# A change to a kernel

A Trainium2 kernel in raw Bass. Each change is traced through the code before it is run; then its result is given, and at the end why.

## The inputs

From the reference program:

~~~python
D_MODEL = 1024
BATCH = 1
SEQ = 512
DEPTH = 1
SSM_EXPAND = 2
SSM_D_INNER = SSM_EXPAND * D_MODEL
SSM_HEAD_DIM = 64
SSM_N_HEADS = SSM_D_INNER // SSM_HEAD_DIM
SSM_N_GROUPS = 4
SSM_D_STATE = 128
SSM_CONV = 4
SSM_CHUNK = 128
SSM_CONV_DIM = SSM_D_INNER + 2 * SSM_N_GROUPS * SSM_D_STATE
ATT_HEAD_DIM = 128
ATT_HEADS_PER_GROUP = 4
ATT_PATTERNS = ((128, 1), (512, 4), (2048, 16))
ATT_N_HEADS = ATT_HEADS_PER_GROUP * len(ATT_PATTERNS)
ATT_QKV_DIM = 3 * ATT_N_HEADS * ATT_HEAD_DIM
ATT_OUT_DIM = ATT_HEADS_PER_GROUP * ATT_HEAD_DIM
ATT_BLOCK = 128
ROPE_THETA = 10000.0
N_BRANCH = 2
D_FF = -(-8 * D_MODEL // (3 * 256)) * 256
IN_PROJ_SIZES = (SSM_D_INNER, SSM_CONV_DIM, SSM_N_HEADS, ATT_QKV_DIM, N_BRANCH * D_MODEL)
IN_PROJ_DIM = sum(IN_PROJ_SIZES)
EPS = 1e-6
DEPTH_2 = 2
N_A_LAYERS = DEPTH_2 // 2
N_B_LAYERS = DEPTH_2 - N_A_LAYERS
A_HEADS = 8
A_HEAD_DIM = D_MODEL // A_HEADS // 2
B_HEADS = 16
B_HEAD_DIM = D_MODEL // B_HEADS
D_FF_2 = 2816
def setup_inputs(seed=0):
    out = dict(first_inputs(seed))
    for name, value in second_inputs(seed + 1).items():
        if name != "x":
            out[name + "_2"] = value
    return out
def setup_inputs(seed=0):
    import zlib
    import numpy as np
    out = dict(_drawn_inputs(seed))
    spreads = {}
    factors = {'b_gate': 8.0,
     'conv_b': 3.439,
     'a_lam_q1_2': 3.432,
     'a_lam_k1_2': 2.911,
     'b_f_2': 21.8,
     'b_norm_pre_2': 4.758}
    for name, (base, spread) in spreads.items():
        noise = np.random.default_rng([zlib.crc32(name.encode()), seed]).standard_normal(out[name].shape)
        drawn = base * np.exp(spread * noise) if base else spread * noise
        out[name] = __import__('jax').numpy.asarray(drawn.astype(out[name].dtype))
    for name, factor in factors.items():
        out[name] = (out[name] * factor).astype(out[name].dtype)
    return out
~~~

## The kernel

This version passes the check below. Parts that the changes do not touch are left out, as marked.

~~~python
import math
from contextlib import ExitStack
import numpy as np
import concourse.bass as bass
from concourse import mybir
F32 = mybir.dt.float32
F32R = mybir.dt.float32r
BF16 = mybir.dt.bfloat16
ACT = mybir.ActivationFunctionType
ALU = mybir.AluOpType
AX = mybir.AxisListType
P = 128
S = 512
NB = S // P
D = 1024
DC = D // P
PANEL = 256
SLAB = 2
# ... lines 19 to 24 left out
DI, HD, NG, NS, KCONV = 2048, 64, 4, 128, 4
NH = DI // HD
HG = NH // NG
GW = DI // NG
XBC = DI + 2 * NG * NS
AH, AG = 4, 3
ADIM = 128
QKV0 = DI + XBC + NH
GATE0 = QKV0 + 3 * AH * AG * ADIM
DFF = 2816
FT = DFF // P
FP = DFF // PANEL
H2 = 8
PAIRS = 4
BH = 16
# ... lines 40 to 50 left out
K512, K1024, K2816 = ((SLAB,) * (k // P // SLAB) for k in (GW, D, DFF))
# ... lines 52 to 70 left out
PAN, SLB, SPLIT, NPAN = {}, {}, {}, {}
_p = _s = 0
for _k, _n, _c in STREAM:
    PAN[_k], SLB[_k], SPLIT[_k], NPAN[_k] = _p, _s, _c, _n
# ... lines 75 to 81 left out
    if (key, panel) in TWINS:
        return SLB[key] + 2 * k
    if (key, panel) in SECOND:
# ... lines 85 to 88 left out
def half(key, panel, n):
# ... lines 90 to 151 left out
NEXT, BRANCHES, UNSCALED = (3, 5, 7, 9), (2, 4, 6, 8, 10), (1, 3, 5, 7, 9)
SPREADS = [k for k in range(11) if k not in BRANCHES]
# ... lines 154 to 167 left out
def order2(names):
# ... lines 169 to 171 left out
    for j in range(PAIRS):
# ... lines 173 to 177 left out
        for u in range(8 * j, 8 * j + 8):
# ... lines 179 to 188 left out
            done = (u - 5) // NB
# ... lines 190 to 206 left out
def build(nc, I, out):
    ctx = ExitStack()
    with ctx:
# ... lines 210 to 222 left out
        TOP = nc.sbuf_usable_end // 64 * 64
# ... lines 224 to 231 left out
        ones = r.put("ones", [P, P])
        tri = r.put("tri", [P, P])
# ... lines 234 to 237 left out
        rstd_bc = r.put("rstd_bc", [P, S])
# ... lines 239 to 245 left out
        dtv = r.put("dtv", [P, 3, NH])
        bfv = r.put("bfv", [P, BH])
# ... lines 248 to 250 left out
        XT_AT = TOP - 16 * KB
        XT = Region(XT_AT, TOP).put("XT", [P, DC, S])
# ... lines 253 to 281 left out
        gain = r.put("gain", [P, 2, GW])
# ... lines 283 to 288 left out
        dx, da, de, dr, dz, dz2, dq, ddec = [r.put(n, [P, NB, NH]) for n in ("dx", "da", "de", "dr", "dz", "dz2", "dq", "ddec")]
        dacs, dt_rows = r.put("dacs", [NH, S]), r.put("dt_rows", [NH, S])
# ... lines 291 to 319 left out
        fu = r.put("fu", [P, 4, S + 2])
        facc = r.put("facc", [P, 4, S])
        fg = r.put("fg", [P, 2, S])
# ... lines 323 to 325 left out
        opB_hi = r.put("opB_hi", [P, DC, S], F32R)
        opB_lo = r.put("opB_lo", [P, DC, S], F32R)
        tbias = Region(A0, A0 + 16 * KB).put("tbias", [P, H2, S])
        q2 = [r.put(f"q2_{j}", [P, 2, S]) for j in range(2)]
        k2 = [r.put(f"k2_{j}", [P, 2, S]) for j in range(2)]
        v2 = [r.put(f"v2_{j}", [P, NB, PANEL]) for j in range(2)]
# ... lines 332 to 342 left out
        fx, fa, fe, fr, fz, fz2, fq = [r.put(n, [P, NB, BH]) for n in ("fx", "fa", "fe", "fr", "fz", "fz2", "fq")]
        fc, f_rows = r.put("fc", [BH, S]), r.put("f_rows", [BH, S])
        PS = ctx.enter_context(nc.psum_tensor("PS", [P, 4, S], F32))
        AUX = ctx.enter_context(nc.psum_tensor("AUX", [P, 4, S], F32))
# ... lines 347 to 351 left out
        slab_done = sem("slab_done")
        first_half_done = sem("first_half_done")
        evicted = sem("evicted")
# ... lines 355 to 358 left out
        bc_done, bc_ready = sem("bc_done"), sem("bc_ready")
# ... lines 360 to 363 left out
        sp_act, sp_step = sem("sp_act"), sem("sp_step")
# ... lines 365 to 377 left out
        fgate, fprod, hid_high, hid_ready = (sem(n) for n in ("fgate", "fprod", "hid_high", "hid_ready"))
        fconv_t0, fconv_tap = sem("fconv_t0"), sem("fconv_tap")
# ... lines 380 to 397 left out
        def source(key, panel, i):
# ... lines 399 to 402 left out
            if name in ("C", "B", "xs", "z"):
                first = {"C": DI + DI + NG * NS, "B": DI + DI, "xs": DI + GW * (a or 0), "z": GW * (a or 0)}[name]
# ... lines 405 to 407 left out
            if name in ("q1", "k1", "v1"):
                part = ("q1", "k1", "v1").index(name)
# ... lines 410 to 428 left out
        def psum_fm(key, panel, m):
            return PS[:, 2 * ((PAN[key] + panel) % 2) + m, :]
# ... lines 431 to 438 left out
        def _(sp):
            def load_x(n):
                sp.dma_start(XT[:, 2 * n:2 * n + 2, :], xT.rearrange("(c p) t -> p c t", p=P)[:, 2 * n:2 * n + 2, :]).then_inc(x_in[n], 16)
            def fetch_slab(key, panel, k, i):
                w, c0, col, n = source(key, panel, i)
                c0, chunks = c0 + sum(SPLIT[key][:k]), SPLIT[key][k]
# ... lines 445 to 455 left out
            for key, n, _ in STREAM:
                first = 0
                if (key, 0) in SECOND:
                    continue
                if (key, 0) in TWINS:
# ... lines 461 to 464 left out
                    first = 2 if twin[0] == key else 1
# ... lines 466 to 494 left out
        def _(pe):
# ... lines 496 to 519 left out
            def twin_mm(key, norm):
                a, b = (key, 0), TWINS[key, 0]
                wait(pe, evicted, 2 * (PAN[a[0]] + 1) - 2)
                wait(pe, evicted, 2 * PAN[key])
                total = sum(SPLIT[key])
                ready, base = FIRST_USE[key]
                order = [(t, c) for c in range(total - 2) for t in (a, b)] + [(a, total - 2), (a, total - 1), (b, total - 2), (b, total - 1)]
                for t, c in order:
                    s = slab_no(*t, c // SLAB)
                    if c % SLAB == 0:
                        pe.wait_ge(slab_split, s + 1)
                    if t == a:
                        pe.wait_ge(ready, base + c + 1)
# ... lines 533 to 539 stand in the diff
                hi, lo = operand(key)
                p = PAN[key] + panel
                nk = len(SPLIT[key])
                s = place(key, panel, k, i)
                if k == 0:
                    wait(pe, evicted, 2 * (p + 2 * i) - 2)
                    if name == "so" and panel == 0:
                        pe.wait_ge(aux0_read, USE0[("Cp", 4 * key[1] + 3)] + 1)
                    if name == "ao" and panel == 0:
                        pe.wait_ge(o1_ready, 16)
                wait(pe, slab_split, s + 2 * nk * i + 1)
                wh, wl = whi[s % SPL], wlo[s % SPL]
                c0 = sum(SPLIT[key][:k])
                total = sum(SPLIT[key])
                for c in range(SPLIT[key][k]):
                    if panel == 0 and key in FIRST_USE:
                        ready, base = FIRST_USE[key]
                        pe.wait_ge(ready, base + c0 + c + 1)
                    last = chunk(key, panel, s, c, c0 + c, total)
                last.then_inc(slab_done, 1)
# ... lines 560 to 562 left out
            LAST_FOUR = 4
            def last_panel(key):
                panel, nk = 3, len(SPLIT[key])
                hi, lo = operand(key)
                first = nk - LAST_FOUR
                for k in range(first):
                    slab(key, panel, k)
                if first == 0:
                    wait(pe, evicted, 2 * (PAN[key] + panel) - 2)
# ... lines 572 to 586 left out
            def sum_squares(k):
                if k == 0:
                    pe.wait_ge(first_in, 16 * N_FIRST)
                if k in NEXT:
                    pe.wait_ge(next_sum, NEXT.index(k) + 1)
                else:
                    pe.wait_ge(acc_ready, ADDED0[k] + (DC - 1 if k in BRANCHES else DC))
                for t in range(NB):
                    last = nc.tensor.matmul(AUX[:, 3, t:t + 1], acc[:, t * P:(t + 1) * P], ones[:, 0:1], start=t == 0, stop=k not in BRANCHES,
                                            skip_group_check=True)
                if k in BRANCHES:
                    pe.wait_ge(sq_ready, SQUARES0[k] + DC)
                    for t in range(NB):
                        last = nc.tensor.matmul(AUX[:, 3, t:t + 1], sq[:, 1, t * P:(t + 1) * P], ones[:, 0:1], start=False, stop=True,
                                                skip_group_check=True)
                last.then_inc(ss_done, 1)
# ... lines 603 to 605 left out
            def spread(k):
                pe.wait_ge(rstd_ready, k + 1)
                for t in range(NB):
                    last = nc.tensor.matmul(AUX[:, 3, t * P:(t + 1) * P], rstd_col[:, t:t + 1].broadcast_to([P, P]), ident[:], start=True, stop=True)
                last.then_inc(bc_done, 1)
            def branch_norm(k):
                sum_squares(k)
                keep_warm(WARM_FACTORS)
                spread(k)
# ... lines 615 to 629 stand in the diff
                if panels > 2:
                    with pe.Fori(2, panels // 2) as i:
                        panel_mm(key, 0, i)
                        panel_mm(key, 1, i)
            def bias_line(h):
                if h == 0:
                    pe.wait_ge(relw_ready, 3)
                    pe.wait_ge(bc_ready, 1)
# ... lines 638 to 650 left out
            def narrow_transposes(key, rows, width):
                pe.wait_ge(evicted, 2 * (PAN[key] + 1))
# ... lines 653 to 661 left out
            pe.wait_ge(sp_step, 15)
# ... lines 663 to 783 left out
            def attention(names, fox):
                u_base = 32 * fox
                def scores(u):
                    tile, qb = u // NB, u % NB
                    j, hh = tile // 2, tile % 2
                    width, q0 = (qb + 1) * P, qb * P
# ... lines 790 to 794 left out
                    for e in range(2):
                        rows = slice(64 * e, 64 * e + 64)
# ... lines 797 to 802 left out
                tiles = 8 * fox
                for tok in order2(names):
# ... lines 805 to 818 left out
                    elif kind in "TV":
# ... lines 820 to 822 left out
                        if kind == "T":
                            wait(pe, oT_ready, tiles)
# ... lines 825 to 836 left out
                        elif kind == "V":
                            pe.wait_ge(pT2_act, U + 1)
                            if qb == 0 and hh == 0:
                                pe.wait_ge(evicted, 2 * (PAN[(names[2], j)] + 1))
                            if fox:
                                pe.wait_ge(pT2_dve, u + 1)
                                for e in range(2):
                                    for b in range(qb + 1):
                                        last = nc.tensor.matmul(AUX[:, 2, e * 64:e * 64 + 64], pT[:, e, b, :],
                                                                v2[j % 2][:, b, hh * P + e * 64:hh * P + e * 64 + 64], start=b == 0, stop=b == qb)
                            else:
                                wait(pe, o2_read, u)
                                for b in range(qb + 1):
                                    last = nc.tensor.matmul(AUX[:, 3, 0:P], pT[:, u % 2, b, :], v2[j % 2][:, b, hh * P:(hh + 1) * P],
                                                            start=b == 0, stop=b == qb)
# ... lines 852 to 858 stand in the diff
            panel_mm("awo", 2)
            last_panel("awo")
            branch_norm(4)
            after_norm(("fin", 0), 5, 2 * FP)
            for n in range(3):
                panel_mm(("fout", 0), n)
            last_panel(("fout", 0))
            branch_norm(6)
# ... lines 867 to 885 stand in the diff
                slab("bwo", n, 3)
            panel_mm("bwo", 2)
            last_panel("bwo")
            branch_norm(8)
            after_norm(("fin", 1), 9, 2 * FP)
            for n in range(3):
                panel_mm(("fout", 1), n)
            last_panel(("fout", 1))
            branch_norm(10)
        @block.scalar
        def _(act):
            A = nc.scalar.activation
            def col(name, n):
                return vec[:, COL[name] + n:COL[name] + n + 1] if isinstance(n, int) else vec[:, bass.ds(COL[name] + n, 1)]
# ... lines 900 to 906 left out
                load(dtv[:, 0:2, :].rearrange("p a n -> p (a n)"), bass.AP(tensor=I["dtv"].tensor, offset=0, ap=[[0, P], [1, 2 * NH]]), const_in)
                load(bfv[:], bass.AP(tensor=I["bfv"].tensor, offset=0, ap=[[0, P], [1, BH]]), const_in)
# ... lines 909 to 914 left out
            def high(dst, src, gain):
                A(dst, src, ACT.Copy, scale=gain).then_inc(op_hi, 1)
            def norm(k):
                act.wait_ge(ss_done, k + 1)
                A(std[:], AUX[:, 3, 0:NB], ACT.Sqrt, bias=EPS, scale=1.0 / D).then_inc(std_ready, 1)
# ... lines 920 to 935 left out
            def conv_panel(key, panel, q0):
                for m in range(2):
# ... lines 938 to 942 left out
                    A(cacc[:, q % 2, :], cu[:, q % 2, KCONV - 1:KCONV - 1 + S], ACT.Identity, bias=col("conv_b", tile),
                      scale=col("conv_w", 24 * (KCONV - 1) + tile)).then_inc(conv_t0, 1)
# ... lines 945 to 987 left out
            def silu_gate(g, panel):
# ... lines 989 to 992 left out
                for t in range(NB):
                    A(zbuf[:, t, panel * PANEL:(panel + 1) * PANEL], psum_tm(key, panel)[:, t, :], ACT.Silu,
                      scale=rstd_col[:, t:t + 1]).then_inc(z_ready, 1)
            def scan_step(tok):
# ... lines 997 to 1005 left out
                elif kind == "A":
# ... lines 1007 to 1009 left out
                    for h in range(HG):
                        A(M[:, u % 2, h, :], acs_row[:, u % 2, h, :], ACT.Relu, bias=tokc[:, c, 1, g * HG + h:g * HG + h + 1],
                          scale=-1.0).then_inc(decay_step, 1)
# ... lines 1013 to 1053 left out
            for tok in ATT1:
# ... lines 1055 to 1065 left out
                if kind == "S":
# ... lines 1067 to 1069 left out
                    A(prob[:, 0:2 * W1].rearrange("p (g k) -> p g k", g=2), AUX[:, 0:2, 0:W1], ACT.Exp, bias=astat[:, u % 2, 2:3],
                      scale=ADIM ** -0.5, accum_out=astat[:, u % 2, 3:4]).then_inc(exp1, 1)
                    A(prob[:, 2 * W1:2 * W1 + W0], AUX[:, 2, 0:W0], ACT.Exp, bias=astat[:, u % 2, 2:3],
                      scale=ADIM ** -0.5, accum_out=astat[:, u % 2, 4:5]).then_inc(exp1, 1)
# ... lines 1074 to 1081 left out
                elif kind == "X":
                    act.wait_ge(ot1_done, u + 1)
                    A(o1_hi[:, h, qb * P:(qb + 1) * P], AUX[:, 3, 0:P], ACT.Copy).then_inc(o1_high, 1)
# ... lines 1085 to 1087 left out
            for c in range(DC):
                act.wait_ge(mix_sum, c + 1)
                A(mix_hi[:, c, :], mixed[:, c, :], ACT.Copy).then_inc(mix_high, 1)
            for c in range(DC):
                act.wait_ge(evicted, 2 * PAN["mix"] + c + 1)
# ... lines 1093 to 1095 left out
            def ffn1_body(i):
                for m in range(2):
                    act.wait_ge(evicted, 2 * PAN["ffn1"] + 4 * i + m + 1)
                    A(fg[:, m, :], facc[:, m, :], ACT.Silu).then_inc(fgate, 1)
                for m in range(2):
                    act.wait_ge(fprod, 2 * i + m + 1)
                    A(hid_hi[:, bass.ds(2 * i + m, 1), :], facc[:, 2 + m:3 + m, :], ACT.Copy).then_inc(hid_high, 1)
# ... lines 1103 to 1105 left out
            for c in range(DC):
                act.wait_ge(evicted, 2 * PAN["down1"] + c + 1)
                squares(XT[:, c, :], 2, c)
            norm(2)
            def prepare(k, dst, name, first, src_ready):
                for c in range(DC):
                    act.wait_ge(res_ready, src_ready + c + 1)
                    high(dst[:, c, :], XT[:, c, :], col(name, first + c))
                    A(next_squares[:, :, c], XT[:, c, :], ACT.Square).then_inc(next_sq, 1)
            def branch_squares(key, k):
                for c in range(DC - 1):
                    act.wait_ge(evicted, 2 * PAN[key] + c + 1)
                    squares(branch[:, c, :], k, c)
                act.wait_ge(slab_done, slab_end(key, 3))
                squares(PS[:, 2 * ((PAN[key] + 3) % 2) + 1, :], k, DC - 1)
                norm(k)
            def fin(l, k):
                def body(i, first):
                    n0 = 44 * l
                    for half in range(2):
# ... lines 1126 to 1137 stand in the diff
                act.wait_ge(first_scaled, UNSCALED.index(k) + 1)
                with act.Fori(0, FP) as i:
                    body(i, False)
            def softmax_units(names, fox):
                for tok in order2(names):
                    kind, u = tok[0], tok[1]
                    if kind in ("slab", "epi"):
# ... lines 1145 to 1147 left out
                    width = (qb + 1) * P
# ... lines 1149 to 1157 left out
                    elif kind == "T":
# ... lines 1159 to 1165 left out
                        A(dst, AUX[:, 2, 0:width].rearrange("p (b q) -> p b q", q=P), ACT.Copy).then_inc(pT2_act, 1)
# ... lines 1167 to 1170 left out
                    elif kind == "Y":
                        act.wait_ge(o2_stat, NB * (u + 1))
                        A(ostat[:, u % 2, NB:2 * NB], ostat[:, u % 2, 0:NB], ACT.Sqrt, bias=SUB_EPS, scale=1.0 / P).then_inc(o2_std, 1)
                    elif kind == "X":
                        act.wait_ge(ot2_done, 8 * fox + u + 1)
                        A(oT[:, u, :], AUX[:, 2 + fox, :], ACT.Copy, scale=1.0 if fox else subg[:, 0:1]).then_inc(oT_ready, 1)
                    elif kind == "O":
                        act.wait_ge(slab_done, slab_end((names[2], PAIRS - 1), 0))
                        act.wait_ge(oT_ready, 8 * fox + u + 1)
                        A(opA_hi[:, u, :], oT[:, u, :], ACT.Copy).then_inc(op_hi, 1)
# ... lines 1181 to 1186 left out
            act.wait_ge(evicted, 2 * PAN["down1"] + DC)
            act.wait_ge(hid_ready, FT)
            act.wait_ge(bias_out, 16)
            load(tbias[:], bass.AP(tensor=bias_dram.tensor, offset=P - 1, ap=[[LINE - 1, P], [P * LINE, H2], [1, S]]), tbias_in)
            norm(3)
            softmax_units(("q2", "k2", "v2"), 0)
            branch_squares("awo", 4)
            prepare(5, opA_hi, "ffn_norm_pre_2", 0, DC)
            norm(5)
            fin(0, 5)
            branch_squares(("fout", 0), 6)
# ... lines 1198 to 1205 stand in the diff
            act.wait_ge(ccol_ready, 1)
            load(c_dram, fc[:], c_out)
            A(ccol[:].rearrange("p t h -> p (t h)"), AUX[:, 3, 0:NB * BH], ACT.Copy).then_inc(ccol_ready, 1)
            act.wait_ge(c_out, 16)
            load_negc(0)
            softmax_units(("q3", "k3", "v3"), 1)
            branch_squares("bwo", 8)
# ... lines 1213 to 1217 left out
        def _(dve):
            V = nc.vector
            def col(name, n):
                return vec[:, COL[name] + n:COL[name] + n + 1] if isinstance(n, int) else vec[:, bass.ds(COL[name] + n, 1)]
            V.memset(rstd_bc[:], 1.0).then_inc(warm_ready, 1)
            dve.wait_ge(first_in, 16 * N_FIRST)
            n_op = [0]
            def low(dst, src, gain, high_part):
                n_op[0] += 1
                dve.wait_ge(op_hi, n_op[0])
                if gain is None:
                    V.tensor_tensor(dst, src, high_part.bitcast(F32), ALU.subtract).then_inc(op_ready, 1)
                else:
                    V.scalar_tensor_tensor(dst, src, gain, high_part.bitcast(F32), ALU.mult, ALU.subtract).then_inc(op_ready, 1)
            def add_squares(k, c):
# ... lines 1233 to 1236 left out
                else:
                    dve.wait_ge(acc_ready, ADDED0[k] + c)
                    V.tensor_tensor(acc[:], acc[:], sq[:, c % 2, :], ALU.add).then_inc(acc_ready, 1)
            def sum_next_squares(k):
# ... lines 1241 to 1271 stand in the diff
                add_squares(0, c)
            dve.wait_ge(const_in, 16 * N_CONST)
            V.tensor_copy(relw[:], relb[:].unsqueeze(2).broadcast_to([BUCKETS, H2, P])).then_inc(relw_ready, 1)
            V.tensor_copy(mask1[:], mask_in[:]).then_inc(relw_ready, 1)
            V.tensor_copy(ident_bf[:], ident[:]).then_inc(relw_ready, 1)
            norm(0)
# ... lines 1278 to 1280 left out
            def done(key, panel, i=0):
                dve.wait_ge(slab_done, place(key, panel, len(SPLIT[key]) - 1, i) + 1 + 2 * len(SPLIT[key]) * i)
            def conv_panel(key, panel, q0):
                done(key, panel)
                for m in range(2):
                    wait(dve, conv_t0, q0 + m - 1)
                    wait(dve, conv_tap, 3 * q0 + m - 1 if q0 else 0)
                    V.tensor_tensor(cu[:, m, KCONV - 1:KCONV - 1 + S], psum_fm(key, panel, m), rstd_bc[:], ALU.mult).then_inc(evicted, 1)
                for j in range(KCONV - 1):
                    for m in range(2):
# ... lines 1291 to 1296 left out
                        V.scalar_tensor_tensor(cacc[:, m, :], cu[:, m, j:j + S], col("conv_w", 24 * j + tile), cacc[:, m, :],
                                               ALU.mult, ALU.add).then_inc(conv_tap, 1)
            conv_panel("C", 0, 0)
            def bias_line(h):
                dve.wait_ge(line_mm, h + 1)
                b = 2 * (h % 2)
                V.tensor_tensor(line[:, h, 0:S], AUX[:, b, :], future[:, 0:S], ALU.add).then_inc(line_ready, 1)
                V.tensor_tensor(line[:, h, S:LINE], AUX[:, b + 1, 0:P], future[:, S:LINE], ALU.add).then_inc(line_ready, 1)
# ... lines 1305 to 1311 left out
            V.tensor_reduce(lams[:, 0:2], lamt[:], AX.X, ALU.add).then_inc(lam_step, 1)
            V.tensor_scalar(subg[:], col("a_subln_2", 0), 1.0 - LAM0, None, ALU.mult).then_inc(lam_step, 1)
            conv_panel("B", 0, 4)
            conv_panel("B", 1, 6)
            def softplus(p, s0, a0):
                a, e, r_, z, z2, q = p
                n = [s0]
                def step(ins):
                    n[0] += 1
                    ins.then_inc(sp_step, 1)
                    dve.wait_ge(sp_step, n[0])
                dve.wait_ge(sp_act, a0 + 2)
                step(V.tensor_scalar(r_[:], e[:], 2.0, None, ALU.add))
                step(V.reciprocal(r_[:], r_[:]))
                step(V.tensor_tensor(z[:], e[:], r_[:], ALU.mult))
                step(V.tensor_tensor(z2[:], z[:], z[:], ALU.mult))
                step(V.tensor_scalar(q[:], z2[:], 1.0 / 15, None, ALU.mult))
                for k in (13, 11, 9, 7, 5, 3):
                    step(V.scalar_tensor_tensor(q[:], q[:], 1.0 / k, z2[:], ALU.add, ALU.mult))
# ... lines 1331 to 1344 stand in the diff
            step(V.scalar_tensor_tensor(dz[:], tokc[:, :, 0, :], -1.0, dtv[:, 2, :].unsqueeze(1).broadcast_to([P, NB, NH]), ALU.mult, ALU.mult))
            dve.wait_ge(cum_done, 1)
            both = AUX[:, 3, 0:2 * NB * NH].rearrange("p (k t h) -> p k t h", k=2, h=NH)
            V.tensor_copy(ddec[:], both[:, 1]).then_inc(dec_ready, 1)
            dve.wait_ge(dec_ready, 1)
            step(V.tensor_tensor(ddec[:], ddec[:], both[:, 0], ALU.subtract))
# ... lines 1351 to 1356 left out
            def spread(ap):
                return ap.unsqueeze(2).broadcast_to([P, HG, HD])
            n_state, n_y = [0], [0]
            def scan_step(tok):
# ... lines 1361 to 1366 left out
                elif kind == "A":
# ... lines 1368 to 1374 left out
                    V.tensor_tensor(heads(xdt[:, u % 2, :]), xs, spread(tokc[:, c, 0, hs]), ALU.mult).then_inc(xdt_ready, 1)
                    if c < NB - 1:
                        V.tensor_tensor(heads(xdd[:, u % 2, :]), xs, spread(tokc[:, c, 2, hs]), ALU.mult).then_inc(xdd_ready, 1)
                    dve.wait_ge(aux1_done, USE1[tok] + 1)
                    V.tensor_tensor(cbm[:, u % 2, :], AUX[:, 1, 0:P], tri[:], ALU.mult).then_inc(aux1_read, 1)
# ... lines 1380 to 1382 left out
                elif kind == "Bp":
# ... lines 1384 to 1398 left out
                    def step(ins):
                        k[0] += 1
                        ins.then_inc(y_step, 1)
                        dve.wait_ge(y_step, k[0])
# ... lines 1403 to 1421 left out
                elif kind == "Cp":
                    dve.wait_ge(y_hi, u + 1)
                    part = slice(c * P, (c + 1) * P)
# ... lines 1425 to 1435 left out
            def rotate_panel(key):
# ... lines 1437 to 1439 left out
                T = 2 * PAN[key]
# ... lines 1441 to 1450 left out
            def values_panel(key, dst, first):
                done(key, 0)
                for t in range(NB):
                    ins = V.tensor_scalar(dst[:, t, first:first + PANEL], psum_tm(key, 0)[:, t, :], rstd_col[:, t:t + 1], None, ALU.mult)
# ... lines 1455 to 1485 left out
            for tok in ATT1:
# ... lines 1487 to 1526 left out
                elif kind == "X":
                    dve.wait_ge(o1_high, u + 1)
                    part = slice(qb * P, (qb + 1) * P)
                    V.tensor_tensor(o1_lo[:, h, part], AUX[:, 3, 0:P], o1_hi[:, h, part].bitcast(F32), ALU.subtract).then_inc(o1_ready, 1)
            dve.wait_ge(gate_sig, 16)
            dve.wait_ge(gate_mul, 8)
            for panel in range(4):
                done("ao", panel)
                for m in range(2):
                    c = 2 * panel + m
                    wait(dve, mix_sum, c - 1)
                    V.tensor_tensor(gtmp[:, m, :], psum_fm("ao", panel, m), gate1[:, c, :], ALU.mult).then_inc(evicted, 1)
                for m in range(2):
                    c = 2 * panel + m
                    dve.wait_ge(evicted, 2 * (PAN["ao"] + panel) + m + 1)
                    V.tensor_tensor(mixed[:, c, :], mixed[:, c, :], gtmp[:, m, :], ALU.add).then_inc(mix_sum, 1)
# ... lines 1543 to 1547 left out
            def half_done(key):
                dve.wait_ge(first_half_done, 1 + ("mix", "down1", "awo", ("fout", 0), "bwo", ("fout", 1)).index(key))
            def mix_residual(c):
                dve.wait_ge(x_in[c // 2], 32)
                V.tensor_tensor(XT[:, c, :], XT[:, c, :], psum_fm("mix", c // 2, c % 2), ALU.add).then_inc(evicted, 1)
            def mix_operand(c):
                dve.wait_ge(evicted, 2 * PAN["mix"] + c + 1)
# ... lines 1555 to 1561 left out
                    mix_operand(2 * panel + m)
            half_done("mix")
            mix_residual(6)
            mix_operand(6)
# ... lines 1566 to 1580 stand in the diff
                    V.tensor_tensor(facc[:, 2 + m, :], facc[:, 2 + m, :], fg[:, m, :], ALU.mult).then_inc(fprod, 1)
                for m in range(2):
                    dve.wait_ge(hid_high, 2 * i + m + 1)
                    V.tensor_tensor(hid_lo[:, bass.ds(2 * i + m, 1), :], facc[:, 2 + m:3 + m, :], hid_hi[:, bass.ds(2 * i + m, 1), :].bitcast(F32),
                                    ALU.subtract).then_inc(hid_ready, 1)
            ffn1(0)
            with dve.Fori(1, FP) as i:
                ffn1(i)
            def down_residual(c):
                V.tensor_tensor(XT[:, c, :], XT[:, c, :], psum_fm("down1", c // 2, c % 2), ALU.add).then_inc(evicted, 1)
# ... lines 1591 to 1597 left out
            down_residual(6)
            add_squares(2, 6)
            done("down1", 3)
            down_residual(7)
# ... lines 1602 to 1608 stand in the diff
                for c in range(1, DC):
                    scale(c)
                    if nxt:
                        next_low(*nxt, c - 1, ready0)
# ... lines 1613 to 1623 stand in the diff
                    done(key, panel)
                    for m in range(2):
                        evict(2 * panel + m)
                    for m in range(2):
                        add_squares(k, 2 * panel + m)
                half_done(key)
                evict(6)
                add_squares(k, 6)
                done(key, 3)
                dve.wait_ge(sq_ready, SQUARES0[k] + DC)
                evict(7)
                def scale(c):
                    V.tensor_tensor(AUX[:, 1 + c % 2, :], branch[:, c, :], AUX[:, 3, :], ALU.mult).then_inc(res_scaled, 1)
# ... lines 1637 to 1676 stand in the diff
                    values_panel(key, v2[j % 2], 0)
                    return
                done(key, 0)
                for m in range(2):
                    if name[0] == "q":
                        V.scalar_tensor_tensor(q2[j % 2][:, m, :], psum_fm(key, 0, m), 0.125, rstd_bc[:], ALU.mult, ALU.mult).then_inc(evicted, 1)
                    else:
                        V.tensor_tensor(k2[j % 2][:, m, :], psum_fm(key, 0, m), rstd_bc[:], ALU.mult).then_inc(evicted, 1)
            def softmax_units(names, fox):
                for tok in order2(names):
# ... lines 1687 to 1694 left out
                    width = (qb + 1) * P
                    st = bstat[:, u % 4]
                    if kind == "M":
# ... lines 1698 to 1701 left out
                        if fox:
                            dve.wait_ge(negc_in[tile % 2], 16 * (tile // 2 + 1))
                            dve.wait_ge(ccol_ready, 1)
                            for e in range(2):
                                ins = V.scalar_tensor_tensor(x[:, e], negc[:, tile % 2, e, 0:width], ccol[:, qb, 2 * tile + e:2 * tile + e + 1],
                                                             AUX[:, e, 0:width], ALU.subtract, ALU.add)
                            ins.then_inc(sc_ready, 1)
                        else:
                            if u == 0:
                                dve.wait_ge(tbias_in, 16)
                            V.tensor_tensor(x, AUX[:, 0:2, 0:width], tbias[:, tile, S - width:S].unsqueeze(1).broadcast_to([P, 2, width]),
                                            ALU.add).then_inc(sc_ready, 1)
# ... lines 1714 to 1717 left out
                    elif kind == "T" and fox:
                        dve.wait_ge(tr2_done, 32 + 2 * u + 2)
                        wait(dve, pv2_done, U)
                        V.tensor_copy(pT[:, 1, 0:qb + 1, :], AUX[:, 3, 0:width].rearrange("p (b q) -> p b q", q=P)).then_inc(pT2_dve, 1)
                    elif kind == "D":
                        dve.wait_ge(exp2, 2 * U + 2)
                        V.reciprocal(st[:, 6:8], st[:, 4:6]).then_inc(r2_step, 1)
                        if not fox:
# ... lines 1726 to 1730 left out
                            V.tensor_scalar(dif[:, u % 2, 0:width], sc[:, u % 2, 1, 0:width], st[:, 10:11], None, ALU.mult).then_inc(r2_step, 1)
# ... lines 1732 to 1749 left out
                        V.reciprocal(ostat[:, u % 2, 2 * NB:3 * NB], ostat[:, u % 2, NB:2 * NB]).then_inc(o2_rstd, 1)
                        dve.wait_ge(o2_rstd, u + 1)
                        V.tensor_tensor(osb2[:, u % 2], osb2[:, u % 2], ostat[:, u % 2, 2 * NB:3 * NB].unsqueeze(2).broadcast_to([P, NB, P]),
                                        ALU.mult).then_inc(o2_normed, 1)
# ... lines 1754 to 1779 stand in the diff
    c = {}
    d = S - 1 - np.arange(LINE)
    exact = BUCKETS // 2
    far = exact + (np.log(np.maximum(d, 1).astype(f) / f(exact)) / f(math.log(128 / exact)) * f(BUCKETS - exact)).astype(np.int32)
# ... lines 1784 to 1817 left out
    arrays, I = {}, {}
    for n, v in data.items():
        arrays[f"in_{n}_dram"] = v = np.ascontiguousarray(v)
        I[n] = nc.dram_tensor(f"in_{n}_dram", v.shape, mybir.dt.from_np(v.dtype), kind="ExternalInput").ap()
# ... lines 1822 to 1825 left out
~~~

## The check

Each version is built for the chip and then run in the instruction-level simulator with its race detector on. The run must end, and the outputs must be finite and agree with the reference within bounds. A version can fail by a data race, a semaphore race, a deadlock, NaN or inf, wrong values, a read of memory that it has not written, or a refusal by the build. The simulator fills memory that was never written with NaN and refuses most reads of bytes that still belong to an earlier tile.

## Change 1, to the kernel above

~~~diff
--- before.py
+++ after.py
@@ -533,7 +533,7 @@
                     last = chunk(*t, s, c % SLAB, c, total)
                     if c % SLAB == SLAB - 1:
                         last.then_inc(slab_done, 1)
-                    if (t, c) == (a, total - 1) and norm == 0:
+                    if (t, c) == (a, total - 1) and norm in (0, 1):
                         sum_squares(norm)
             def slab(key, panel, k, i=0):
                 name = key if isinstance(key, str) else key[0]
@@ -615,15 +615,20 @@
                 keep_warm(WARM_RESIDUAL)
             def factors_between(k, key, panel):
                 slab(key, panel, 0)
-                sum_squares(k)
-                slab(key, panel, 1)
-                spread(k)
-                slab(key, panel, 2)
+                if k == 1:
+                    spread(k)
+                    slab(key, panel, 1)
+                    slab(key, panel, 2)
+                else:
+                    slab(key, panel, 1)
+                    sum_squares(k)
+                    slab(key, panel, 2)
+                    spread(k)
+                slab(key, panel, 3)
             def after_norm(key, k, panels):
                 twin_mm(key, k)
                 if k:
                     factors_between(k, key, 2)
-                    slab(key, 2, 3)
                     panel_mm(key, 3)
                 else:
                     spread(k)
@@ -852,7 +857,6 @@
                             last.then_inc(pv2_done, 1)
             twin_mm(("q2", 0), 3)
             factors_between(3, ("v2", 0), 0)
-            slab(("v2", 0), 0, 3)
             attention(("q2", "k2", "v2"), 0)
             for n in range(2):
                 slab("awo", n, 3)
@@ -867,19 +871,17 @@
             twin_mm(("k3", 0), 7)
             factors_between(7, ("v3", 0), 0)
             narrow_transposes("f", f_rows, BH)
-            slab(("v3", 0), 0, 3)
-            slab(("q3", 0), 0, 0)
-            pe.wait_ge(sp_step, 31)
+            for k in range(3):
+                slab(("q3", 0), 0, k)
+            pe.wait_ge(sp_step, 33)
             for t in range(NB):
-                for b in range(t + 1):
-                    part = tri if b == t else ones
-                    nc.tensor.matmul(AUX[:, 3, t * BH:(t + 1) * BH], part[:], fz[:, b, :], start=b == 0, stop=b == t)
-                for b in range(t + 1):
-                    part = tri if b == t else ones
-                    last = nc.tensor.matmul(AUX[0:BH, 2, t * P:(t + 1) * P], fz[:, b, :], part[:], start=b == 0, stop=b == t)
+                sums = [(tri, fz[:, t, :])] + [(ones, fz[:, 0, :] if t == 1 else fr[:, t, :])] * (t > 0)
+                for n, (part, x) in enumerate(sums):
+                    nc.tensor.matmul(AUX[:, 3, t * BH:(t + 1) * BH], part[:], x, start=n == 0, stop=n == len(sums) - 1)
+                for n, (part, x) in enumerate(sums):
+                    last = nc.tensor.matmul(AUX[0:BH, 2, t * P:(t + 1) * P], x, part[:], start=n == 0, stop=n == len(sums) - 1)
             last.then_inc(c_done, 1)
-            for k in range(1, len(K1024)):
-                slab(("q3", 0), 0, k)
+            slab(("q3", 0), 0, 3)
             pe.wait_ge(ccol_ready, 2)
             attention(("q3", "k3", "v3"), 1)
             for n in range(2):
@@ -1126,12 +1128,11 @@
                         for m in range(2):
                             j = 2 * half + m
                             act.wait_ge(evicted, 2 * PAN[("fin", l)] + 4 * i + j + 1)
-                            A(facc[:, j, :], fu[:, j, 2:2 + S], ACT.Identity, bias=col("ffn_conv_b_2", 44 * l + FT * half + m + 2 * i),
-                              scale=col("ffn_conv_w_2", 132 * l + 88 + FT * half + m + 2 * i)).then_inc(fconv_t0, 1)
+                            A(facc[:, j, :], fu[:, j, 2:2 + S], ACT.Copy, scale=col("ffn_conv_w_2", 132 * l + 88 + FT * half + m + 2 * i)).then_inc(fconv_t0, 1)
                         if half == 0:
                             for m in range(2):
                                 act.wait_ge(fconv_tap, 88 * l + 8 * i + 3 + m)
-                                A(fg[:, m, :], facc[:, m, :], ACT.Gelu_apprx_tanh).then_inc(fgate, 1)
+                                A(fg[:, m, :], facc[:, m, :], ACT.Gelu_apprx_tanh, bias=col("ffn_conv_b_2", 44 * l + m + 2 * i)).then_inc(fgate, 1)
                     for m in range(2):
                         act.wait_ge(fprod, FT * (l + 1) + 2 * i + m + 1)
                         A(hid_hi[:, bass.ds(2 * i + m, 1), :], facc[:, 2 + m:3 + m, :], ACT.Copy).then_inc(hid_high, 1)
@@ -1198,8 +1199,7 @@
             prepare(7, opA_hi, "kv_norm_2", 0, 2 * DC)
             for c in range(DC):
                 high(opB_hi[:, c, :], XT[:, c, :], col("b_norm_pre_2", c))
-                if c == 3:
-                    norm(7)
+            norm(7)
             softplus((fa, fe), fx, 3, 17, -1.0)
             act.wait_ge(c_done, 1)
             A(fc[:], AUX[0:BH, 2, :], ACT.Copy).then_inc(ccol_ready, 1)
@@ -1241,31 +1241,31 @@
                 i = NEXT.index(k)
                 dve.wait_ge(next_sq, DC * (i + 1))
                 V.tensor_reduce(acc[:], next_squares[:], AX.X, ALU.add).then_inc(next_sum, 1)
-            def factors_done(k):
+            def factors(k):
                 dve.wait_ge(std_ready, k + 1)
                 V.reciprocal(rstd_col[:], std[:]).then_inc(rstd_ready, 1)
+            def factors_done(k):
+                factors(k)
                 dve.wait_ge(bc_done, k + 1)
-            def next_norm(k, panels, tiles, gain, meanwhile=None):
-                for n, (key, panel) in enumerate(panels):
-                    done(key, panel)
-                    for m in range(2):
-                        V.tensor_copy(tiles[2 * n + m], psum_fm(key, panel, m)).then_inc(evicted, 1)
-                if meanwhile:
-                    meanwhile()
-                factors_done(k)
-                dve.wait_ge(evicted, 2 * (PAN[panels[-1][0]] + panels[-1][1] + 1))
-                for n, tile in enumerate(tiles):
-                    if gain and n < 2:
-                        ins = V.scalar_tensor_tensor(tile, tile, gain, AUX[:, 3, :], ALU.mult, ALU.mult)
+            def copy_first(key, tiles):
+                done(key, 0)
+                for m in range(2):
+                    V.tensor_copy(tiles[m], psum_fm(key, 0, m)).then_inc(evicted, 1)
+            def scale_first(key, tiles, gain=None):
+                dve.wait_ge(evicted, 2 * PAN[key] + 2)
+                for m in range(2):
+                    if gain:
+                        ins = V.scalar_tensor_tensor(tiles[m], tiles[m], gain, rstd_bc[:], ALU.mult, ALU.mult)
                     else:
-                        ins = V.tensor_tensor(tile, tile, AUX[:, 3, :], ALU.mult)
+                        ins = V.tensor_tensor(tiles[m], tiles[m], rstd_bc[:], ALU.mult)
                 ins.then_inc(first_scaled, 1)
+            def broadcast(k):
+                dve.wait_ge(bc_done, k + 1)
                 V.tensor_copy(rstd_bc[:], AUX[:, 3, :]).then_inc(bc_ready, 1)
                 dve.wait_ge(bc_ready, SPREADS.index(k) + 1)
             def norm(k):
-                factors_done(k)
-                V.tensor_copy(rstd_bc[:], AUX[:, 3, :]).then_inc(bc_ready, 1)
-                dve.wait_ge(bc_ready, SPREADS.index(k) + 1)
+                factors(k)
+                broadcast(k)
             for c in range(DC):
                 dve.wait_ge(x_in[c // 2], 16)
                 low(opA_lo[:, c, :], XT[:, c, :], col("norm_mix", c), opA_hi[:, c, :])
@@ -1331,14 +1331,16 @@
                 step(V.scalar_tensor_tensor(q[:], q[:], 1.0, z[:], ALU.add, ALU.mult))
                 dve.wait_ge(sp_act, a0 + 3)
                 return step, q, a
-            def narrow_out(key, rows, x, bias, n, width):
+            def narrow_rows(key, rows, width):
                 done(key, 0)
                 V.tensor_tensor(rows[:], psum_fm(key, 0, 0)[0:width, :], rstd_bc[0:width, :], ALU.mult).then_inc(evicted, 2)
+            def narrow_columns(x, bias, n, width):
                 dve.wait_ge(narrow_done, n)
                 V.tensor_tensor(x[:], AUX[:, 3, 0:NB * width].rearrange("p (t h) -> p t h", h=width),
                                 bias.unsqueeze(1).broadcast_to([P, NB, width]), ALU.add).then_inc(sp_step, 1)
             dve.wait_ge(bias_out, 16)
-            narrow_out("dt", dt_rows, dx, dtv[:, 0, :], 1, NH)
+            narrow_rows("dt", dt_rows, NH)
+            narrow_columns(dx, dtv[:, 0, :], 1, NH)
             step, q, a = softplus((da, de, dr, dz, dz2, dq), 1, 0)
             step(V.scalar_tensor_tensor(tokc[:, :, 0, :], q[:], 2.0, a[:], ALU.mult, ALU.add))
             dve.wait_ge(a_exp, 1)
@@ -1566,15 +1568,19 @@
             done("mix", 3)
             mix_residual(7)
             mix_operand(7)
-            next_norm(1, [("ffn1", n) for n in range(2)], [facc[:, m, :] for m in range(4)], None)
+            copy_first("ffn1", [facc[:, m, :] for m in range(2)])
+            norm(1)
             def ffn1(i):
                 T = 2 * PAN["ffn1"]
-                if not isinstance(i, int):
+                first = isinstance(i, int)
+                if not first:
                     dve.wait_ge(hid_ready, 2 * i)
-                    for half in range(2):
-                        done("ffn1", half, i)
-                        for m in range(2):
-                            V.tensor_tensor(facc[:, 2 * half + m, :], psum_fm("ffn1", half, m), rstd_bc[:], ALU.mult).then_inc(evicted, 1)
+                for half in range(first, 2):
+                    done("ffn1", half, i)
+                    for m in range(2):
+                        V.tensor_tensor(facc[:, 2 * half + m, :], psum_fm("ffn1", half, m), rstd_bc[:], ALU.mult).then_inc(evicted, 1)
+                if first:
+                    scale_first("ffn1", [facc[:, m, :] for m in range(2)])
                 for m in range(2):
                     dve.wait_ge(fgate, 2 * i + m + 1)
                     dve.wait_ge(evicted, T + 4 * i + 3 + m)
@@ -1602,7 +1608,7 @@
             def next_low(name, first, c, ready0):
                 dve.wait_ge(res_ready, ready0 + c + 1)
                 low(opA_lo[:, c, :], XT[:, c, :], col(name, first + c), opA_hi[:, c, :])
-            def chunks(scale, add, k, ready0, nxt):
+            def chunks(scale, add, k, ready0, nxt, first):
                 factors_done(k)
                 scale(0)
                 add(0)
@@ -1613,11 +1619,12 @@
                     add(c)
                 if nxt:
                     next_low(*nxt, DC - 1, ready0)
+                    copy_first(*first)
                     sum_next_squares(k + 1)
             def final_norm(c):
                 V.scalar_tensor_tensor(XT[:, c, :], XT[:, c, :], col("norm_final", c), AUX[:, 3, :], ALU.mult, ALU.mult).then_inc(res_ready, 1)
-            chunks(lambda c: None, final_norm, 2, 0, ("a_norm_pre_2", 0))
-            def residual(key, k, name, first, nxt, layer):
+            chunks(lambda c: None, final_norm, 2, 0, ("a_norm_pre_2", 0), (("q2", 0), [q2[0][:, m, :] for m in range(2)]))
+            def residual(key, k, name, first, nxt, layer, first_panel):
                 def evict(c):
                     V.tensor_copy(branch[:, c, :], psum_fm(key, c // 2, c % 2)).then_inc(evicted, 1)
                 for panel in range(3):
@@ -1637,40 +1644,58 @@
                 def add(c):
                     dve.wait_ge(res_scaled, DC * layer + c + 1)
                     V.scalar_tensor_tensor(XT[:, c, :], AUX[:, 1 + c % 2, :], col(name, first + c), XT[:, c, :], ALU.mult, ALU.add).then_inc(res_ready, 1)
-                chunks(scale, add, k, DC * (layer + 1), nxt)
+                chunks(scale, add, k, DC * (layer + 1), nxt, first_panel)
+            fu_first = [fu[:, m, 2:2 + S] for m in range(2)]
             def fin(l, k):
-                T = 2 * PAN[("fin", l)]
-                def scale_half(i, half):
-                    done(("fin", l), half, i)
+                key = ("fin", l)
+                def evict(i, half, ahead=0):
+                    if isinstance(i, int):
+                        done(key, 2 * i + half)
+                    else:
+                        done(key, half + 2 * ahead, i)
                     for m in range(2):
-                        V.tensor_tensor(fu[:, 2 * half + m, 2:2 + S], psum_fm(("fin", l), half, m), rstd_bc[:], ALU.mult).then_inc(evicted, 1)
-                def pair(i):
-                    for half in range(2):
-                        if not isinstance(i, int):
-                            scale_half(i, half)
-                        for tap in range(2):
-                            for m in range(2):
-                                j = 2 * half + m
-                                if tap == 0:
-                                    dve.wait_ge(fconv_t0, 44 * l + 4 * i + j + 1)
-                                else:
-                                    dve.wait_ge(fconv_tap, 88 * l + 8 * i + 4 * half + 1 + m)
-                                V.scalar_tensor_tensor(facc[:, j, :], fu[:, j, tap:tap + S], col("ffn_conv_w_2", 132 * l + 44 * tap + FT * half + m + 2 * i),
-                                                       facc[:, j, :], ALU.mult, ALU.add).then_inc(fconv_tap, 1)
+                        V.tensor_tensor(fu[:, 2 * half + m, 2:2 + S], psum_fm(key, half, m), rstd_bc[:], ALU.mult).then_inc(evicted, 1)
+                def taps(i, half):
+                    for tap in range(2):
+                        for m in range(2):
+                            j = 2 * half + m
+                            if tap == 0:
+                                dve.wait_ge(fconv_t0, 44 * l + 4 * i + j + 1)
+                            else:
+                                dve.wait_ge(fconv_tap, 88 * l + 8 * i + 4 * half + 1 + m)
+                            V.scalar_tensor_tensor(facc[:, j, :], fu[:, j, tap:tap + S], col("ffn_conv_w_2", 132 * l + 44 * tap + FT * half + m + 2 * i),
+                                                   facc[:, j, :], ALU.mult, ALU.add).then_inc(fconv_tap, 1)
+                def products(i):
                     for m in range(2):
                         dve.wait_ge(fgate, FT * (l + 1) + 2 * i + m + 1)
                         dve.wait_ge(fconv_tap, 88 * l + 8 * i + 7 + m)
-                        V.tensor_tensor(facc[:, 2 + m, :], facc[:, 2 + m, :], fg[:, m, :], ALU.mult).then_inc(fprod, 1)
+                        V.scalar_tensor_tensor(facc[:, 2 + m, :], facc[:, 2 + m, :], col("ffn_conv_b_2", 44 * l + FT + m + 2 * i), fg[:, m, :],
+                                               ALU.add, ALU.mult).then_inc(fprod, 1)
                     for m in range(2):
                         dve.wait_ge(hid_high, FT * (l + 1) + 2 * i + m + 1)
                         V.tensor_tensor(hid_lo[:, bass.ds(2 * i + m, 1), :], facc[:, 2 + m:3 + m, :], hid_hi[:, bass.ds(2 * i + m, 1), :].bitcast(F32),
                                         ALU.subtract).then_inc(hid_ready, 1)
                 V.memset(fu[:, :, 0:2], 0.0).then_inc(pads, 1)
                 dve.wait_ge(pads, 2 + l)
-                next_norm(k, [(("fin", l), n) for n in range(2)], [fu[:, m, 2:2 + S] for m in range(4)], None)
-                pair(0)
-                with dve.Fori(1, FP) as i:
-                    pair(i)
+                norm(k)
+                evict(0, 1)
+                scale_first(key, fu_first)
+                taps(0, 0)
+                dve.wait_ge(fconv_tap, 88 * l + 4)
+                evict(1, 0)
+                taps(0, 1)
+                products(0)
+                with dve.Fori(1, FP - 1) as i:
+                    taps(i, 0)
+                    evict(i, 1)
+                    taps(i, 1)
+                    dve.wait_ge(fconv_tap, 88 * l + 8 * i + 4)
+                    evict(i, 0, 1)
+                    products(i)
+                taps(FP - 1, 0)
+                evict(FP - 1, 1)
+                taps(FP - 1, 1)
+                products(FP - 1)
             def qkv2(key):
                 name, j = key
                 if name[0] == "v":
@@ -1754,26 +1779,37 @@
             dve.wait_ge(lam_act, 2)
             V.scalar_tensor_tensor(lams[:, 4:5], lams[:, 2:3], LAM0, lams[:, 3:4], ALU.add, ALU.subtract).then_inc(lam_step, 1)
             dve.wait_ge(lam_step, 4)
-            next_norm(3, [(("q2", 0), 0), (("k2", 0), 0)], [t[:, m, :] for t in (q2[0], k2[0]) for m in range(2)], 0.125)
+            norm(3)
+            qkv2(("k2", 0))
+            scale_first(("q2", 0), [q2[0][:, m, :] for m in range(2)], 0.125)
             qkv2(("v2", 0))
             softmax_units(("q2", "k2", "v2"), 0)
-            residual("awo", 4, "a_norm_post_2", 0, ("ffn_norm_pre_2", 0), 0)
+            residual("awo", 4, "a_norm_post_2", 0, ("ffn_norm_pre_2", 0), 0, (("fin", 0), fu_first))
             fin(0, 5)
-            residual(("fout", 0), 6, "ffn_norm_post_2", 0, ("kv_norm_2", 0), 1)
-            def opB_lows(first):
-                for c in range(first, first + 4):
-                    low(opB_lo[:, c, :], XT[:, c, :], col("b_norm_pre_2", c), opB_hi[:, c, :])
-            next_norm(7, [(("k3", 0), 0)], [k2[0][:, m, :] for m in range(2)], None, lambda: opB_lows(0))
-            narrow_out("f", f_rows, fx, bfv[:], 2, BH)
-            opB_lows(4)
+            k_first = [k2[0][:, m, :] for m in range(2)]
+            residual(("fout", 0), 6, "ffn_norm_post_2", 0, ("kv_norm_2", 0), 1, (("k3", 0), k_first))
+            def opB_low(c):
+                low(opB_lo[:, c, :], XT[:, c, :], col("b_norm_pre_2", c), opB_hi[:, c, :])
+            for c in range(3):
+                opB_low(c)
+            factors(7)
+            for c in range(3, 7):
+                opB_low(c)
+            broadcast(7)
+            narrow_rows("f", f_rows, BH)
+            opB_low(7)
+            scale_first(("k3", 0), k_first)
+            narrow_columns(fx, bfv[:], 2, BH)
             step, q, a = softplus((fa, fe, fr, fz, fz2, fq), 18, 3)
             step(V.scalar_tensor_tensor(fz[:], q[:], 2.0, a[:], ALU.mult, ALU.add))
+            step(V.tensor_tensor(fr[:, 2, :], fz[:, 0, :], fz[:, 1, :], ALU.add))
+            step(V.tensor_tensor(fr[:, 3, :], fr[:, 2, :], fz[:, 2, :], ALU.add))
             qkv2(("v3", 0))
             qkv2(("q3", 0))
             softmax_units(("q3", "k3", "v3"), 1)
-            residual("bwo", 8, "b_norm_post_2", 0, ("ffn_norm_pre_2", 8), 2)
+            residual("bwo", 8, "b_norm_post_2", 0, ("ffn_norm_pre_2", 8), 2, (("fin", 1), fu_first))
             fin(1, 9)
-            residual(("fout", 1), 10, "ffn_norm_post_2", 8, None, 3)
+            residual(("fout", 1), 10, "ffn_norm_post_2", 8, None, 3, None)
     return nc
 def shape_constants():
     f = np.float32
~~~

### Trace

**Step 1. Hunks in order.**
- PE `twin_mm`: `sum_squares(1)` now runs inside the ffn1 twin (AUX bank 3, `acc`, `ss_done`).
- PE `factors_between`: new order of slabs, sums and spread; slab 3 moves inside, and the outside `slab(...,3)` calls go.
- PE fox part: three q3 slabs come before the sums; `sp_step` 31 becomes 33; prefix sums use `fr`.
- ACT `fin`: convolution bias leaves `facc`; the first half gets it in Gelu.
- ACT: `norm(7)` follows all eight opB highs.
- DVE: `next_norm` is split into `copy_first`, `scale_first`, `factors` and `broadcast`.
- DVE: `narrow_out` is split; `ffn1(0)` evicts half 1 itself.
- DVE `chunks`: `copy_first` precedes `sum_next_squares`.
- DVE `fin`: software pipeline with early `evict(i, 0, 1)`; bias enters the product.
- DVE tail: new order around norms 3 and 7; two more `step`s into `fr`.

**Step 2. ffn1, k=1.** Can PE stall in the twin? 1 is not in `NEXT`, so it waits `acc_ready >= ADDED0[1] + DC`. The body of `mix_operand` is partly left out, but the old code ran `next_norm(1, ...)` directly after `mix_operand(7)` with no `meanwhile`, and its norm needed that sum; the additions therefore precede it. `copy_first` waits only for panel 0, whose last `slab_done` comes before `sum_squares`. Panel 2 starts at evicted 2·PAN+2, which `copy_first` gives. `spread(1)` waits `rstd_ready` 2; DVE gives it in `norm(1)` after `std_ready`. Panel 3 needs 2·PAN+4, from half 1 in `ffn1(0)`: `range(True, 2)` is just 1. No cycle appears.

AUX bank 3's earlier attention readers are closed by `pe.wait_ge(o1_ready, 16)` before "ao". `scale_first` waits evicted 2·PAN+2, so the copy has landed, and `rstd_bc` has landed through `bc_ready`.

**Step 3. `bc_ready` and `first_scaled` counts.** SPREADS is [0,1,3,5,7,9]. `norm(0)`, `norm(1)`, `norm(3)`, `norm(5)`, `broadcast(7)` and `norm(9)` each add one: values 1 to 6, as waited. `first_scaled` goes 1 to 5 for k = 1,3,5,7,9, matching UNSCALED.

**Step 4. q2, k=3.** v2's slab 0 needs q2 evicted, supplied in `chunks`. `sum_squares(3)` after slab 1 needs `next_sum`, issued after that copy; ACT's squares need only `res_ready`. `spread(3)` follows slab 2. DVE then runs `norm(3)`, evicts k2 scaled, scales q2 by 0.125, then evicts v2. Since `first_scaled` now follows k2's eviction, it covers both tiles. PE's score waits are left out; neither the evicted total nor `first_scaled` comes earlier than what it stands for.

**Step 5. Early copies over another buffer?** `copy_first` may write `q2[0]`, `fu` or `k2[0]` while ACT still writes `next_squares`. The address of `next_squares` is left out, so no overlap is shown. `branch` reads are finished by then: each `add` waits `res_scaled`. PE reaches the twin only after its earlier matmuls. The copies go to `fu[:, m, 2:2+S]`, disjoint from the pads memset of columns 0:2.

**Step 6. `fin` evictions.** With b = 2·PAN, counts are: copy of panel 0 gives b+2, `evict(0,1)` b+4, `evict(1,0)` b+6. Trip i=1: `evict(1,1)` b+8, then `evict(1,0,1)` takes panel 4, b+10. Trip 9 takes panels 19 and 20; the tail takes 21, giving b+44. ACT's wait b+4i+j+1 names the same panels. For the threshold, `done(key, 2, 1)` adds 2·4·1 to panel 2's end, which is panel 4's end. Bank parity holds: panel 2i+2 uses `half` 0. PE panel p waits 2p−2, so only panel p−2 must be out; the early eviction needs panel 2i, already out.

**Step 7. `fin` write-after-read.** Does `evict(i,0,1)` overwrite `fu[:,0:2]` too soon? `dve.wait_ge(fconv_tap, 88*l + 8*i + 4)` covers all four first-half taps, and they waited `fconv_t0`, so ACT's read is over. For `evict(i,1)`, `products(i-1)` waited up to 8(i−1)+8, all second-half taps.

`facc[:,0:2]` for i+1 is written by ACT after its own Gelu(i), and after taps(i,0). `facc[:,2:4]` for i+1 awaits `evict(i+1,1)`, queued behind `hid_lo` of i on DVE, whose queue the Trainium skill's ScalarE/VectorE account calls strict FIFO; a following op does not start until the pipe drains. `fg` for i+1 waits taps(i+1,0), which come after products(i). These are guarded.

**Step 8. `fin` progress.** DVE's taps(i,0) need ACT's copies after body(i−1), which ended on fprod; products(i−1) gave those. ACT then runs Gelu, waits `evict(i,1)`, copies, waits fprod. Prologue: `evict(1,0)` waits panel 2, whose PE `spread` already has `rstd_ready` from `norm(k)`. No cycle.

**Step 9. `fin` arithmetic and operands.** Gelu takes bias index 44l+m+2i; the product adds index 44l+FT+m+2i, exactly the old two halves. The taps are linear, so adding bias last is the same sum. `Copy` with a per-partition scale is already used by `high`; the ScalarE page says ACTIVATE takes pointer scale and bias. The DVE pointer scalar in `scalar_tensor_tensor` has the same form as in the taps.

**Step 10. Norm 7 ordering.** DVE: copy k3, sum squares, opB_low 0–2, `factors(7)`, lows 3–6, `broadcast(7)`, f rows, low 7, scale k3. ACT's eight highs need nothing from these lows, so `norm(7)` arrives. PE: v3 slabs 0,1, sums, slab 2, spread, slab 3, transposes (wait f evicted), then three q3 slabs using chunks 0–5; all lows precede `narrow_columns`. q3 needs f evicted, not v3. `narrow_done` precedes q3 on PE, so DVE is not held. `broadcast(7)` reads AUX 3 before the f eviction which releases the transposes.

**Step 11. Prefix sums.** `narrow_columns` leaves `sp_step` at 18; softplus has 5+6+1=12 steps, to 30; `fz` 31; `fr[:,2]` 32; `fr[:,3]` 33. `fr[:,2]`=fz0+fz1 and `fr[:,3]`=fz0+fz1+fz2. t=0 has one term, t=1 adds fz0, t=2 and 3 add `fr`. The reciprocal in `fr` was last read by an awaited step. Banks 2 and 3 each hold one open group at a time, with `start` on its first matmul, which satisfies the accumulation rule of the PSUM page.

**Step 12. Weighing.** The riskiest new access is the early eviction into `fu[:,0:2]`; the wait at 8i+4 closes it. The remaining doubt is the unseen place of `next_squares`. No printed line produces a fault, so the forecast is that it passes.

Verdict before the run: it passes the check (chance of passing: 83 in 100).

### Result

The version passed the check. It also gave the right result on a Trainium2 chip.

## Why change 1 passed

A near version failed with a data race:

~~~text
RaceCondition: Single-core race (core 0)
WRITE(fu_147) without proper synchronization with prior op READ(fu_147) which is DVE instruction #1206, but this WRITE is only synchronized with DVE instructions through #1205.
[cut]
~~~

From that version to this one:

~~~diff
--- before.py
+++ after.py
@@ -1682,4 +1682,5 @@
                 scale_first(key, fu_first)
                 taps(0, 0)
+                dve.wait_ge(fconv_tap, 88 * l + 4)
                 evict(1, 0)
                 taps(0, 1)
@@ -1689,4 +1690,5 @@
                     evict(i, 1)
                     taps(i, 1)
+                    dve.wait_ge(fconv_tap, 88 * l + 8 * i + 4)
                     evict(i, 0, 1)
                     products(i)
~~~

The tightest place is the prologue of `fin`. `evict(1, 0)` rewrites `fu[:, 0:2, 2:2 + S]` directly after `taps(0, 0)` reads it. Inside `taps(0, 0)` the tap-1 instructions wait only for `fconv_tap` 88l+1 and 88l+2, so only the two tap-0 instructions are known to be complete. Nothing there waits for the two tap-1 reads, which give 88l+3 and 88l+4. The added `dve.wait_ge(fconv_tap, 88 * l + 4)` waits for both.

The near version lacks that line. Its message names a write to `fu`, an unsynchronised read at DVE #1206 and synchronisation through #1205. Likely #1205 is tap 0 of m=1, #1206 is tap 1 of m=0, and the write is the m=0 eviction. The rule comes from the message: a DVE write must be synchronized with an earlier DVE read of the same bytes, by a wait that covers it or an explicit drain, and queue position was not accepted.

The second added wait, 8i+4 before `evict(i, 0, 1)`, adds no higher count. `taps(i, 1)` has already waited for 8i+5 and 8i+6. `evict(i, 1)` is covered because `products(i-1)` waited to 8(i-1)+8. A version with only the prologue line was not run.

The trace in hindsight. Step 7 decided it, but for the wrong trip: it tested `evict(i,0,1)` in the loop and never the prologue's `evict(1, 0)`, where the added wait is needed.
Step 12, "the wait at 8i+4 closes it", credits a redundant wait in the loop: `taps(i, 1)` already waited to 8i+6. The needed line is `88 * l + 4`.
Step 7, "a following op does not start until the pipe drains", overstates: the VectorE page says a next op that is not held starts earlier, and the near run's message refuses same-queue order for `fu`.
Steps 4 and 10 rest on the left-out panel order of `STREAM`, step 5 on the left-out place of `next_squares`, step 2 partly on left-out `mix_operand` lines. The pass shows no fault at these.

To carry over. When an eviction is moved ahead in a software pipeline, compare, in the prologue as well as the loop, the highest count already waited for with the count of the last read of the overwritten buffer, since waits inside the read sequence stop short of its final instructions.
